# A change to a kernel

A Trainium2 kernel in Tile. Each change is traced through the code before it is run; then its result is given, and at the end why.

## The inputs

From the reference program:

~~~python
D_MODEL = 2048
BATCH = 1
SEQ = 256
DEPTH = 2
HEAD_DIM = 128
N_HEADS_TOTAL = D_MODEL // HEAD_DIM
N_FOX = N_HEADS_TOTAL // 2
N_DIFF = N_HEADS_TOTAL - N_FOX
FOX_WIDTH = N_FOX * HEAD_DIM
DIFF_WIDTH = N_DIFF * HEAD_DIM
MIX_WIDTH = FOX_WIDTH + DIFF_WIDTH
DIFF_QK_DIM = HEAD_DIM // 2
D_FF = 4 * D_MODEL
ROPE_THETA = 500000.0
ROT_DIM = DIFF_QK_DIM // 4
BLOCK_Q = 128
ALPHA = (2.0 * DEPTH) ** 0.25
BETA = (8.0 * DEPTH) ** -0.25
LN_EPS = 1e-5
RMS_EPS = 1e-5
ADA_SCALE = 0.5
_SIZES = [FOX_WIDTH, FOX_WIDTH, FOX_WIDTH, N_FOX, DIFF_WIDTH, DIFF_WIDTH, DIFF_WIDTH]
IN_COLS = sum(_SIZES)
_SPLITS = [int(v) for v in np.cumsum(_SIZES)[:-1]]
kernel_name = "hybrid_fox_diffattn_deepnorm_adaln"
_drawn_inputs = setup_inputs
def setup_inputs(seed: int = 0) -> dict:
    key = jax.random.key(seed)
    ks = jax.random.split(key, 20)
    f32 = jnp.float32
    x = jax.random.normal(ks[0], (BATCH, SEQ, D_MODEL), f32)
    c = jax.random.normal(ks[1], (BATCH, D_MODEL), f32)
    positions = jnp.broadcast_to(jnp.arange(SEQ, dtype=jnp.int32)[None, :], (BATCH, SEQ))
    w_ada = jax.random.normal(ks[2], (DEPTH, D_MODEL, 6 * D_MODEL), f32) * (ADA_SCALE * D_MODEL ** -0.5)
    b_ada = jax.random.normal(ks[3], (DEPTH, 6 * D_MODEL), f32) * 0.02
    col_scale = jnp.concatenate([
        jnp.ones((2 * FOX_WIDTH,), f32), jnp.full((FOX_WIDTH,), BETA, f32),
        jnp.ones((N_FOX + 2 * DIFF_WIDTH,), f32), jnp.full((DIFF_WIDTH,), BETA, f32)])
    w_in = jax.random.normal(ks[4], (DEPTH, D_MODEL, IN_COLS), f32) * (D_MODEL ** -0.5) * col_scale
    b_f = 2.0 + 0.5 * jax.random.normal(ks[5], (DEPTH, N_FOX), f32)
    lambda_q1 = jax.random.normal(ks[6], (DEPTH, DIFF_QK_DIM), f32) * 0.1
    lambda_k1 = jax.random.normal(ks[7], (DEPTH, DIFF_QK_DIM), f32) * 0.1
    lambda_q2 = jax.random.normal(ks[8], (DEPTH, DIFF_QK_DIM), f32) * 0.1
    lambda_k2 = jax.random.normal(ks[9], (DEPTH, DIFF_QK_DIM), f32) * 0.1
    subln_g = 1.0 + 0.02 * jax.random.normal(ks[10], (DEPTH, HEAD_DIM), f32)
    w_o = jax.random.normal(ks[11], (DEPTH, MIX_WIDTH, D_MODEL), f32) * (MIX_WIDTH ** -0.5) * BETA
    ln1_g = 1.0 + 0.02 * jax.random.normal(ks[12], (DEPTH, D_MODEL), f32)
    ln1_b = 0.02 * jax.random.normal(ks[13], (DEPTH, D_MODEL), f32)
    w_up = jax.random.normal(ks[14], (DEPTH, D_MODEL, D_FF), f32) * (D_MODEL ** -0.5)
    w_down = jax.random.normal(ks[15], (DEPTH, D_FF, D_MODEL), f32) * (D_FF ** -0.5) * BETA
    ln2_g = 1.0 + 0.02 * jax.random.normal(ks[16], (DEPTH, D_MODEL), f32)
    ln2_b = 0.02 * jax.random.normal(ks[17], (DEPTH, D_MODEL), f32)
    return {"x": x, "c": c, "positions": positions, "w_ada": w_ada, "b_ada": b_ada,
            "w_in": w_in, "b_f": b_f, "lambda_q1": lambda_q1, "lambda_k1": lambda_k1,
            "lambda_q2": lambda_q2, "lambda_k2": lambda_k2, "subln_g": subln_g,
            "w_o": w_o, "ln1_g": ln1_g, "ln1_b": ln1_b, "w_up": w_up, "w_down": w_down,
            "ln2_g": ln2_g, "ln2_b": ln2_b}
def setup_inputs(seed=0):
    import zlib
    import numpy as np
    out = dict(_drawn_inputs(seed))
    spreads = {}
    factors = {'b_f': 198.592,
     'lambda_q1': 39.584,
     'lambda_k1': 4.29,
     'lambda_q2': 7.972,
     'lambda_k2': 4.619,
     'subln_g': 8.0}
    for name, (base, spread) in spreads.items():
        noise = np.random.default_rng([zlib.crc32(name.encode()), seed]).standard_normal(out[name].shape)
        drawn = base * np.exp(spread * noise) if base else spread * noise
        out[name] = __import__('jax').numpy.asarray(drawn.astype(out[name].dtype))
    for name, factor in factors.items():
        out[name] = (out[name] * factor).astype(out[name].dtype)
    return out
~~~

## The kernel

This version passes the check below.

~~~python
import math
from contextlib import ExitStack
import numpy as np
import concourse.bass as bass
import concourse.tile as tile
from concourse import mybir
from concourse.masks import make_identity
from concourse._compat import with_exitstack
F32 = mybir.dt.float32
F32R = mybir.dt.float32r
I32 = mybir.dt.int32
AF = mybir.ActivationFunctionType
ALU = mybir.AluOpType
PSUM = bass.MemoryType.PSUM
P = 128
D = 2048
S = 256
NT = S // P
KT = D // P
DEPTH = 2
HD = 128
NF = 8
ND = 8
FW = NF * HD
DFF = 4 * D
GRP = 2048
ROT = 16
HALF = ROT // 2
THETA = 500000.0
ALPHA = (2.0 * DEPTH) ** 0.25
LN_EPS = 1e-5
RMS_EPS = 1e-5
BIG = 1e30
CW = 512
OFF_FQ, OFF_FK, OFF_FV = 0, FW, 2 * FW
OFF_FF = 3 * FW
OFF_DQ = OFF_FF + NF
OFF_DK = OFF_DQ + FW
OFF_DV = OFF_DK + FW
RAW_BUFS = 7
W_BUFS = 3
G_BUFS = 10
E1_BUFS = 8
E2_BUFS = 5
PASSES = [(0, 4), (4, 8), (8, 12), (12, 16)]
SKIP = 2
AHEAD = 10
TAIL = 12
OTAIL = 8
HOLD = 6
LEAD = 8
WAIT = ((50, 0), (40, 40))
GAP = 2
PREP = 3
STEP = ((2, 2), (2, 2))
RATES = ((0.8, 0.8, 1.0, 0.52, 1.2), (1.05, 0.83, 0.64, 0.17))
def lambda_init(layer):
    return 0.8 - 0.6 * math.exp(-0.3 * layer)
def short(v, bits):
    m, e = math.frexp(v)
    return math.ldexp(float(round(m * 2**bits)), e - bits)
@with_exitstack
def decoder(ctx: ExitStack, tc: tile.TileContext, x, c, positions, w_ada, b_ada, w_in, b_f,
            lambda_q1, lambda_k1, lambda_q2, lambda_k2, subln_g, w_o, ln1_g, ln1_b, w_up, w_down,
            ln2_g, ln2_b, out):
    nc = tc.nc
    const = ctx.enter_context(tc.tile_pool(name="const", bufs=1))
    big = ctx.enter_context(tc.tile_pool(name="big", bufs=1))
    wp = ctx.enter_context(tc.tile_pool(name="wp", bufs=1))
    gp = ctx.enter_context(tc.tile_pool(name="gp", bufs=1))
    sm = ctx.enter_context(tc.tile_pool(name="sm", bufs=2))
    psum = ctx.enter_context(tc.tile_pool(name="psum", bufs=4, space=PSUM))
    def bank():
        return psum.tile([P, 512], F32, tag="bank", name="bank", bufs=4)
    def mm():
        return psum.tile([P, 512], F32, tag="mm", name="mm", bufs=4)
    def g4(shape, name, dtype=F32):
        return gp.tile(shape, dtype, tag="g4", name=name, bufs=G_BUFS)
    def e1(shape, name, dtype=F32):
        return sm.tile(shape, dtype, tag="e1", name=name, bufs=E1_BUFS)
    def e2(shape, name):
        return sm.tile(shape, F32, tag="e2", name=name, bufs=E2_BUFS)
    crow = e1([KT, P], "crow")
    nc.sync.dma_start(crow, c.rearrange("b (a p) -> (b a) p", p=P))
    ident = const.tile([P, P], F32, name="ident")
    make_identity(nc, ident)
    pc = bank()
    nc.tensor.transpose(pc[:, 0:KT], crow, ident[0:KT, 0:KT])
    cact = const.tile([P, KT], F32, name="cact")
    nc.scalar.activation(cact, pc[:, 0:KT], AF.Silu)
    xacc = big.tile([P, NT, D], F32, name="xacc")
    ones = const.tile([P, P], F32, name="ones")
    nc.vector.memset(ones, 1.0)
    ones_r = const.tile([P, P], F32R, name="ones_r")
    nc.vector.tensor_copy(ones_r, ones)
    badaT = []
    for l in range(DEPTH):
        r1 = e1([96, P], "r1")
        nc.scalar.dma_start(r1, b_ada[l].rearrange("(a p) -> a p", p=P))
        pv = bank()
        nc.tensor.transpose(pv[:, 0:96], r1, ident[0:96, 0:96])
        bT = const.tile([P, 96], F32, name=f"badaT{l}")
        nc.vector.tensor_copy(bT, pv[:, 0:96])
        badaT.append(bT)
    def split_w(raw, a, b, into=None):
        if into is None:
            wh = wp.tile([P, a, b], F32R, tag="wh", name="wh", bufs=W_BUFS)
            wl = wp.tile([P, a, b], F32R, tag="wl", name="wl", bufs=W_BUFS)
        else:
            wh, wl = into
        nc.scalar.copy(wh, raw)
        nc.vector.tensor_sub(wl, raw, wh.bitcast(F32))
        return wh, wl
    def wload(src, a, b, into=None):
        raw = wp.tile([P, a, b], F32, tag="raw", name="raw", bufs=RAW_BUFS)
        nc.sync.dma_start(raw, src)
        return split_w(raw, a, b, into)
    def ada_add(acc, raw, kt, fresh):
        k = cact[:, kt:kt + 1]
        if fresh:
            nc.vector.tensor_scalar(acc, raw, k, None, ALU.mult)
        else:
            nc.vector.scalar_tensor_tensor(acc, raw, k, acc, ALU.mult, ALU.add)
    def ada_T(l, vec, kt0):
        acc = gp.tile([P, 2, CW], F32, tag="acc", name="acc", bufs=1)
        for kt in range(KT):
            raw = wp.tile([P, 2, CW], F32, tag="raw", name="rawa", bufs=RAW_BUFS)
            rows = w_ada[l, kt * P:(kt + 1) * P, :].rearrange("p (v n) -> p v n", n=D)
            nc.sync.dma_start(raw, rows[:, vec:vec + 2, kt0 * P:kt0 * P + CW])
            ada_add(acc, raw, kt, kt == 0)
            if kt < KT - 1:
                yield 1
        def finish():
            ps = bank()
            for f in range(8):
                nc.tensor.matmul(ps[:, f:f + 1], lhsT=acc[:, f // 4, (f % 4) * P:(f % 4 + 1) * P],
                                 rhs=ones[:, 0:1], start=True, stop=True)
            for i in range(2):
                s0 = (vec + i) * KT + kt0
                nc.vector.scalar_tensor_tensor(modT[l, vec + i][:, kt0:kt0 + 4], ps[:, 4 * i:4 * i + 4], float(i),
                                               badaT[l][:, s0:s0 + 4], ALU.add, ALU.add)
        pending[(l, vec, kt0)] = finish
        yield 1
    def ada_G(l, vec):
        gates[l, vec] = []
        for half in range(2):
            c0 = vec * D + half * 1024
            acc = gp.tile([P, 1024], F32, tag="acc", name="acc", bufs=1)
            nc.gpsimd.memset(acc, 0.0)
            nc.sync.dma_start(acc[0:1, :], b_ada[l:l + 1, c0:c0 + 1024])
            for kt in range(KT):
                raw = wp.tile([P, 1024], F32, tag="raw", name="rawa", bufs=RAW_BUFS)
                nc.sync.dma_start(raw, w_ada[l, kt * P:(kt + 1) * P, c0:c0 + 1024])
                ada_add(acc, raw, kt, False)
                if kt < KT - 1:
                    yield 1
            hi, lo = split_w(acc.unsqueeze(1), 1, 1024)
            g = g4([P, 1024], f"gate{l}_{vec}_{half}")
            gates[l, vec].append(g)
            def finish(g=g, hi=hi, lo=lo):
                for q in range(2):
                    qs = slice(q * CW, (q + 1) * CW)
                    ps = bank()
                    nc.tensor.matmul(ps, lhsT=ones_r, rhs=hi[:, 0, qs], start=True, stop=False)
                    nc.tensor.matmul(ps, lhsT=ones_r, rhs=lo[:, 0, qs], start=False, stop=True)
                    nc.scalar.activation(g[:, qs], ps, AF.Identity, bias=ones[:, 0:1])
            pending[(l, vec, "gate", half)] = finish
            yield 1
    modT = {}
    gates = {}
    ready = set()
    pending = {}
    side = []
    rate = [0.0, 0.0]
    later = []
    hold = [0]
    nop = lambda: None
    def want_mod(l, vec, kts=range(0, KT, 4)):
        for v in (vec, vec + 1):
            if (l, v) not in modT:
                modT[l, v] = const.tile([P, KT], F32, name=f"mod{l}_{v}")
        return [ada_T(l, vec, kt0) for kt0 in kts]
    def side_rate(per_block):
        rate[0] = per_block
    def settle(*keys):
        for k in keys or list(pending):
            if k in pending:
                pending.pop(k)()
                ready.add(k)
    def side_pop():
        settle()
        try:
            return next(side[0])
        except StopIteration:
            side.pop(0)
            return 0
    def side_step():
        rate[1] += rate[0]
        while rate[1] >= 1.0 and side:
            rate[1] -= side_pop()
        if not side:
            rate[1] = 0.0
    def side_flush():
        while side:
            side_pop()
        settle()
    def gate_part(key, half):
        side_until(key + ("gate", half))
        return gates[key][half]
    def side_until(*keys):
        while True:
            settle(*keys)
            if all(k in ready for k in keys):
                break
            side_pop()
    tasks = []
    count = [0]
    def spawn(gen, after=0):
        tasks.append([count[0] + after, gen])
    def run_tasks(now=None):
        for t in list(tasks):
            if t[0] <= count[0] or now:
                try:
                    t[0] = count[0] + next(t[1])
                except StopIteration:
                    tasks.remove(t)
    def finish_tasks():
        while tasks:
            run_tasks(True)
    def block(src, a, b, into=None):
        count[0] += 1
        run_tasks()
        settle()
        if hold[0] > 0:
            hold[0] -= 1
        else:
            side_step()
        if later:
            later.pop(0)()
        return wload(src, a, b, into)
    def mm3(o, hi, lo, wh, wl, start, stop):
        nc.tensor.matmul(o, lhsT=hi, rhs=wh, start=start, stop=False)
        nc.tensor.matmul(o, lhsT=hi, rhs=wl, start=False, stop=False)
        nc.tensor.matmul(o, lhsT=lo, rhs=wh, start=False, stop=stop)
    def proj(po, lhs, wrows, c0, kt0, kt1, first=True, last=True):
        for kb in range(kt0, kt1, 2):
            wh, wl = block(wrows(kb, 2, c0, CW), 2, CW)
            need_h(kb + AHEAD)
            for j in range(2):
                kt = kb + j
                for t in range(NT):
                    mm3(po[t], lhs(kt, 0, t), lhs(kt, 1, t), wh[:, j, :], wl[:, j, :],
                        first and kt == kt0, last and kt == kt1 - 1)
    def proj_tail(po, lhs, wrows, c0, kt0, kt1, done):
        room = big.tile([P, 4, 2, 2, CW], F32R, tag="hT", name="room")
        ws = []
        for i, kb in enumerate(range(kt0, kt1, 2)):
            ws.append(block(wrows(kb, 2, c0, CW), 2, CW, (room[:, i, 0], room[:, i, 1]) if i < 4 else None))
        for t in range(NT):
            for kt in range(kt0, kt1):
                wh, wl = ws[(kt - kt0) // 2]
                j = (kt - kt0) % 2
                mm3(po[t], lhs(kt, 0, t), lhs(kt, 1, t), wh[:, j, :], wl[:, j, :], False, kt == kt1 - 1)
            done(t)
    def rows_of(w):
        def f(kb, a, c0, n):
            return w[kb * P:(kb + a) * P, c0:c0 + n].rearrange("(a p) n -> p a n", p=P)
        return f
    mask = const.tile([P, 2, P], F32, name="mask")
    tri = const.tile([P, 2, P], F32, name="tri")
    sel = const.tile([4 * NF, NF], F32, name="sel")
    rowc = const.tile([4 * NF, 5], F32, name="rowc")
    mhalf = const.tile([P, 2], F32, name="mhalf")
    sinT = const.tile([P, NT, HALF], F32, name="sinT")
    cosT = const.tile([P, NT, HALF], F32, name="cosT")
    neglam, subg, bfb, lnT = [], [], [], []
    def constants():
        nc.gpsimd.memset(mhalf, -0.5)
        nc.gpsimd.memset(mask, 0.0)
        nc.gpsimd.affine_select(out=mask[:, 1, :], in_=mask[:, 1, :], compare_op=ALU.is_ge, fill=BIG,
                                base=0, pattern=[[-1, P]], channel_multiplier=1)
        nc.gpsimd.memset(tri, 1.0)
        nc.gpsimd.affine_select(out=tri[:, 0, :], in_=tri[:, 0, :], compare_op=ALU.is_ge, fill=0.0,
                                base=0, pattern=[[1, P]], channel_multiplier=-1)
        nc.gpsimd.memset(sel, 0.0)
        for i in range(4):
            nc.gpsimd.affine_select(out=sel, in_=sel, compare_op=ALU.not_equal, fill=1.0, base=-NF * i,
                                    pattern=[[-1, NF]], channel_multiplier=1)
        nc.gpsimd.memset(rowc, 1.0)
        for i in range(4):
            for base, sign in ((-NF * i, 1), (NF * (i + 1) - 1, -1)):
                nc.gpsimd.affine_select(out=rowc[:, i:i + 1], in_=rowc[:, i:i + 1], compare_op=ALU.is_ge,
                                        fill=0.0, base=base, pattern=[[0, 1]], channel_multiplier=sign)
        nc.gpsimd.affine_select(out=rowc[:, 4:5], in_=rowc[:, 4:5], compare_op=ALU.is_ge, fill=0.0,
                                base=-2 * NF, pattern=[[0, 1]], channel_multiplier=1)
        pos_i = const.tile([P, NT], I32, name="pos_i")
        nc.scalar.dma_start(pos_i, positions[0].rearrange("(t p) -> p t", p=P))
        pos_f = const.tile([P, NT], F32, name="pos_f")
        nc.vector.tensor_copy(pos_f, pos_i)
        inv_freq = np.float32(THETA) ** (-np.arange(0, ROT, 2, dtype=np.float32) / np.float32(ROT))
        shp = [P, NT, HALF]
        ang = const.tile(shp, F32, name="ang")
        for i in range(HALF):
            nc.vector.tensor_scalar(ang[:, :, i], pos_f, float(inv_freq[i]), None, ALU.mult)
        RND = 1.5 * 2.0**23
        turn = const.tile(shp, F32, name="turn")
        nc.vector.tensor_scalar(turn, ang, 1.0 / (2 * math.pi), None, ALU.mult)
        nc.vector.tensor_scalar(turn, turn, RND, None, ALU.add)
        nc.vector.tensor_scalar(turn, turn, -RND, None, ALU.add)
        th = const.tile(shp, F32, name="th")
        nc.vector.tensor_scalar(th, turn, RND * 2.0**11, None, ALU.add)
        nc.vector.tensor_scalar(th, th, -RND * 2.0**11, None, ALU.add)
        tl = const.tile(shp, F32, name="tl")
        nc.vector.tensor_sub(tl, turn, th)
        c1 = short(2 * math.pi, 11)
        c2 = short(2 * math.pi - c1, 11)
        c3 = 2 * math.pi - c1 - c2
        for part, coef in ((th, c1), (tl, c1), (th, c2), (tl, c2), (turn, c3)):
            nc.vector.scalar_tensor_tensor(ang, part, -coef, ang, ALU.mult, ALU.add)
        PI_IN = 3.1415925
        nc.vector.tensor_scalar(ang, ang, PI_IN, -PI_IN, ALU.min, ALU.max)
        nc.scalar.activation(sinT, ang, AF.Sin)
        nc.scalar.activation(cosT, ang, AF.Sin, scale=0.5)
        nc.vector.tensor_mul(cosT, cosT, cosT)
        nc.vector.tensor_scalar(cosT, cosT, -2.0, 1.0, ALU.mult, ALU.add)
        for l in range(DEPTH):
            dots = const.tile([P, 2], F32, name=f"dots{l}")
            for i, (a, b) in enumerate(((lambda_q1, lambda_k1), (lambda_q2, lambda_k2))):
                ta = e1([P, 64], "ta")
                tb = e1([P, 64], "tb")
                nc.scalar.dma_start(ta, a[l:l + 1, :].broadcast_to([P, 64]))
                nc.scalar.dma_start(tb, b[l:l + 1, :].broadcast_to([P, 64]))
                nc.vector.tensor_mul(ta, ta, tb)
                nc.vector.reduce_sum(dots[:, i:i + 1], ta, axis=mybir.AxisListType.X)
            ex = const.tile([P, 2], F32, name=f"ex{l}")
            nc.scalar.activation(ex, dots, AF.Exp)
            nl = const.tile([P, 1], F32, name=f"neglam{l}")
            nc.vector.tensor_sub(nl, ex[:, 1:2], ex[:, 0:1])
            nc.vector.tensor_scalar(nl, nl, -lambda_init(l), None, ALU.add)
            neglam.append(nl)
            sg = const.tile([P, 1], F32, name=f"subg{l}")
            nc.scalar.dma_start(sg, subln_g[l].rearrange("(p o) -> p o", o=1))
            nc.vector.tensor_scalar(sg, sg, 1.0 - lambda_init(l), None, ALU.mult)
            subg.append(sg)
            bf = const.tile([P, NF], F32, name=f"bf{l}")
            nc.scalar.dma_start(bf, b_f[l:l + 1, :].broadcast_to([P, NF]))
            bfb.append(bf)
            r2 = e1([64, P], "r2")
            for i, v in enumerate((ln1_g, ln1_b, ln2_g, ln2_b)):
                nc.scalar.dma_start(r2[i * KT:(i + 1) * KT], v[l].rearrange("(a p) -> a p", p=P))
            pv = bank()
            nc.tensor.transpose(pv[:, 0:64], r2, ident[0:64, 0:64])
            gT = const.tile([P, 64], F32, name=f"lnT{l}")
            nc.vector.tensor_copy(gT, pv[:, 0:64])
            lnT.append(gT)
    h_steps = [None, KT, KT]
    def need_h(upto):
        while h_steps[1] < min(upto, h_steps[2]):
            h_steps[1] = next(h_steps[0])
    def make_h(hT, A, B, kt0, kt1, coef=None):
        for k2 in range(kt0, kt1, 2):
            if coef is not None and k2 % 4 == 0:
                coef(k2)
            pt = bank().rearrange("p (a s) -> p a s", a=2)
            for j in range(2):
                for t in range(NT):
                    nc.tensor.transpose(pt[:, j, t * P:(t + 1) * P],
                                        xacc[:, t, (k2 + j) * P:(k2 + j + 1) * P], ident)
            h32 = e2([P, 2, S], "h32")
            for j in range(2):
                kt = k2 + j
                nc.scalar.activation(h32[:, j, :], pt[:, j, :], AF.Identity,
                                     bias=B[:, kt:kt + 1], scale=A[:, kt:kt + 1])
            nc.vector.tensor_copy(hT[:, k2:k2 + 2, 0, :], h32)
            nc.vector.tensor_sub(hT[:, k2:k2 + 2, 1, :], h32, hT[:, k2:k2 + 2, 0, :].bitcast(F32))
            yield k2 + 2
    def add_gated(po, key, ch, stats, last, tiles=range(NT)):
        g = gate_part(key, ch // 2)[:, (ch % 2) * CW:(ch % 2 + 1) * CW]
        cs = slice(ch * CW, (ch + 1) * CW)
        for t in tiles:
            tmp = e2([P, CW], "tmp")
            nc.vector.tensor_mul(tmp, po[t], g)
            nc.vector.tensor_add(xacc[:, t, cs], xacc[:, t, cs], tmp)
            if last:
                nc.vector.bn_stats(stats[:, t, ch, :], xacc[:, t, cs])
    def row_stats(stats, t):
        mv = sm.tile([P, 2], F32, tag="mv", name="mv")
        nc.vector.bn_aggr(mv, stats[:, t])
        ve = sm.tile([P, 1], F32, tag="ve", name="ve")
        nc.vector.tensor_scalar(ve, mv[:, 1:2], LN_EPS, None, ALU.add)
        rs = sm.tile([P, 1], F32, tag="rs", name="rs")
        nc.gpsimd.tensor_tensor(rs, ve, mhalf[:, 0:1], ALU.pow)
        return mv[:, 0:1], rs
    def normalize(t, q, mean, rs):
        xs = xacc[:, t, q * CW:(q + 1) * CW]
        nc.vector.tensor_scalar(xs, xs, mean, rs, ALU.subtract, ALU.mult)
    def norm_first(stats):
        ms = row_stats(stats, 0)
        for q in range(4):
            normalize(0, q, *ms)
    def norm_h(stats, A, B, coef, end=KT):
        ms = [None] + [row_stats(stats, t) for t in range(1, NT)]
        hT = big.tile([P, KT, 2, S], F32R, tag="hT", name="hT")
        def steps():
            for q in range(4):
                for t in range(1, NT):
                    normalize(t, q, *ms[t])
                yield from make_h(hT, A, B, q * 4, q * 4 + 4, coef)
        h_steps[:] = [steps(), 0, end]
        hold[0] = HOLD
        need_h(AHEAD)
        return hT
    def affine_later(g, b):
        def piece(ch):
            cs = slice(ch * CW, (ch + 1) * CW)
            gb = e2([P, CW], "gb")
            nc.sync.dma_start(gb, g[:, cs].broadcast_to([P, CW]))
            bb = e2([P, CW], "bb")
            nc.sync.dma_start(bb, b[:, cs].broadcast_to([P, CW]))
            for t in range(NT):
                xs = xacc[:, t, cs]
                nc.vector.scalar_tensor_tensor(xs, xs, ALPHA, gb, ALU.mult, ALU.mult)
                nc.vector.scalar_tensor_tensor(xs, bb, ALPHA, xs, ALU.mult, ALU.add)
        pieces = [lambda ch=ch: piece(ch) for ch in range(4)]
        return pieces
    def do_later(pieces, wait=4, every=2):
        later.extend([nop] * wait)
        for p in pieces:
            later.extend([p] + [nop] * every)
    def final_rows():
        res = []
        for ch in range(4):
            cs = slice(ch * CW, (ch + 1) * CW)
            gb = g4([P, 2, CW], "gbf")
            nc.sync.dma_start(gb[:, 0, :], ln2_g[DEPTH - 1:DEPTH, cs].broadcast_to([P, CW]))
            nc.sync.dma_start(gb[:, 1, :], ln2_b[DEPTH - 1:DEPTH, cs].broadcast_to([P, CW]))
            res.append(gb)
        return res
    def final(stats, t, gbs):
        mean, rs = row_stats(stats, t)
        for ch in range(4):
            cs = slice(ch * CW, (ch + 1) * CW)
            xs = xacc[:, t, cs]
            nc.vector.scalar_tensor_tensor(xs, xs, mean, gbs[ch][:, 0, :], ALU.subtract, ALU.mult)
            nc.vector.scalar_tensor_tensor(xs, xs, rs, gbs[ch][:, 1, :], ALU.mult, ALU.add)
            nc.sync.dma_start(out[0, t * P:(t + 1) * P, cs], xs)
    def split_out(dst, kt, src):
        nc.scalar.copy(dst[:, kt, 0, :], src)
        nc.vector.tensor_sub(dst[:, kt, 1, :], src, dst[:, kt, 0, :].bitcast(F32))
    def heads_T(raw, name):
        oT = g4([P, 4, S], name)
        for h2 in range(0, 4, 2):
            pt = bank().rearrange("p (a s) -> p a s", a=2)
            for j in range(2):
                for t in range(NT):
                    nc.tensor.transpose(pt[:, j, t * P:(t + 1) * P],
                                        raw[:, t, (h2 + j) * HD:(h2 + j + 1) * HD], ident)
            nc.scalar.copy(oT[:, h2:h2 + 2, :], pt)
        return oT
    def softmax_rows(ps, qt):
        nk = (qt + 1) * P
        m = mask[:, 1, :] if qt == 0 else mask.rearrange("p a k -> p (a k)")
        s = e1([P, S], "s")[:, 0:nk]
        mn = sm.tile([P, 1], F32, tag="mn", name="mn", bufs=4)
        nc.vector.tensor_tensor_reduce(s, ps, m, 1.0, 3.0e38, ALU.add, ALU.min, mn)
        su = sm.tile([P, 1], F32, tag="su", name="su", bufs=4)
        nc.scalar.activation(s, s, AF.Exp, bias=mn, scale=-1.0, accum_out=su)
        rs = sm.tile([P, 1], F32, tag="rs4", name="rs", bufs=4)
        nc.vector.reciprocal(rs, su)
        return s, rs
    def probs_T(p0, p1):
        pt = bank()
        nc.tensor.transpose(pt[:, 0:P], p0, ident)
        nc.tensor.transpose(pt[:, P:2 * P], p1[:, 0:P], ident)
        nc.tensor.transpose(pt[:, 2 * P:3 * P], p1[:, P:2 * P], ident)
        pT = sm.tile([P, 3 * P], F32, tag="pT", name="pT", bufs=2)
        nc.scalar.copy(pT, pt[:, 0:3 * P])
        return pT
    def fox_head(h, qT, kT, V, FL, FR, MX):
        j = h % 4
        ps = bank().rearrange("p (a s) -> p a s", a=2)
        pr = []
        for qt in range(NT):
            nk = (qt + 1) * P
            nc.tensor.matmul(ps[:, qt, 0:nk], lhsT=qT[:, j, qt * P:(qt + 1) * P], rhs=kT[:, j, 0:nk],
                             start=True, stop=False)
            nc.tensor.matmul(ps[:, qt, 0:nk], lhsT=FL[:, qt * P:(qt + 1) * P], rhs=FR[:, j, 0:nk],
                             start=False, stop=True)
        for qt in range(NT):
            p, rs = softmax_rows(ps[:, qt, 0:(qt + 1) * P], qt)
            nc.scalar.mul(p, p, rs)
            pr.append(p)
        yield GAP
        pT = probs_T(*pr)
        yield GAP
        po = bank()
        v = V[h // 4][:, :, (h % 4) * HD:(h % 4 + 1) * HD]
        nc.tensor.matmul(po[:, 0:S], lhsT=v[:, 0, :], rhs=pT[:, 0:S], start=True, stop=False)
        nc.tensor.matmul(po[:, P:S], lhsT=v[:, 1, :], rhs=pT[:, S:S + P], start=False, stop=True)
        split_out(MX, h, po[:, 0:S])
    def diff_head(l, h, qT, kT, V, MX):
        j = h % 4
        pss = [bank().rearrange("p (a s) -> p a s", a=2) for _ in range(2)]
        for qt in range(NT):
            nk = (qt + 1) * P
            for cc in range(2):
                rr = slice(cc * 64, cc * 64 + 64)
                nc.tensor.matmul(pss[cc][:, qt, 0:nk], lhsT=qT[rr, j, qt * P:(qt + 1) * P],
                                 rhs=kT[rr, j, 0:nk], start=True, stop=True)
        pr = []
        for qt in range(NT):
            nk = (qt + 1) * P
            p1, r1 = softmax_rows(pss[1][:, qt, 0:nk], qt)
            nc.vector.tensor_mul(r1, r1, neglam[l])
            nc.scalar.mul(p1, p1, r1)
            p0, r0 = softmax_rows(pss[0][:, qt, 0:nk], qt)
            nc.vector.scalar_tensor_tensor(p0, p0, r0, p1, ALU.mult, ALU.add)
            pr.append(p0)
        yield GAP
        pT = probs_T(*pr)
        yield GAP
        po = bank()
        v = V[h // 4][:, :, (h % 4) * HD:(h % 4 + 1) * HD]
        nc.tensor.matmul(po[:, 0:P], lhsT=pT[:, 0:P], rhs=v[:, 0, :], start=True, stop=True)
        nc.tensor.matmul(po[:, P:S], lhsT=pT[:, P:S], rhs=v[:, 0, :], start=True, stop=False)
        nc.tensor.matmul(po[:, P:S], lhsT=pT[:, S:S + P], rhs=v[:, 1, :], start=False, stop=True)
        ms = sm.tile([P, NT], F32, tag="ms", name="ms")
        o = e1([P, NT, HD], "o")
        for qt in range(NT):
            nc.scalar.activation(o[:, qt, :], po[:, qt * P:(qt + 1) * P], AF.Square, accum_out=ms[:, qt:qt + 1])
        nc.vector.tensor_scalar(ms, ms, 1.0 / HD, RMS_EPS, ALU.mult, ALU.add)
        ri = sm.tile([P, NT], F32, tag="ri", name="ri")
        nc.gpsimd.tensor_tensor(ri, ms, mhalf, ALU.pow)
        for qt in range(NT):
            nc.scalar.mul(o[:, qt, :], po[:, qt * P:(qt + 1) * P], ri[:, qt:qt + 1])
        yield GAP
        pt = bank()
        for qt in range(NT):
            nc.tensor.transpose(pt[:, qt * P:(qt + 1) * P], o[:, qt, :], ident)
        nc.scalar.mul(MX[:, h, 0, :], pt[:, 0:S], subg[l])
        nc.vector.scalar_tensor_tensor(MX[:, h, 1, :], pt[:, 0:S], subg[l], MX[:, h, 0, :].bitcast(F32),
                                       ALU.mult, ALU.subtract)
    def rope(raw):
        v = raw.rearrange("p t (c d) -> p t c d", d=64)
        x1, x2 = v[:, :, :, 0:HALF], v[:, :, :, HALF:ROT]
        cb = cosT.unsqueeze(2).broadcast_to([P, NT, 8, HALF])
        sb = sinT.unsqueeze(2).broadcast_to([P, NT, 8, HALF])
        t = [e1([P, NT, 8, HALF], f"rope{i}") for i in range(4)]
        nc.vector.tensor_mul(t[0], x1, cb)
        nc.vector.tensor_mul(t[1], x2, sb)
        nc.vector.tensor_mul(t[2], x2, cb)
        nc.vector.tensor_mul(t[3], x1, sb)
        nc.vector.tensor_sub(x1, t[0], t[1])
        nc.vector.tensor_add(x2, t[2], t[3])
    def forget(l, hT, res):
        raw = wp.tile([P, KT, NF], F32, tag="raw", name="fraw", bufs=RAW_BUFS)
        nc.sync.dma_start(raw, w_in[l, :, OFF_FF:OFF_FF + NF].rearrange("(a p) n -> p a n", p=P))
        wf = wp.tile([P, KT, 2 * NF], F32R, tag="wh", name="wf", bufs=W_BUFS)
        nc.scalar.copy(wf[:, :, 0:NF], raw)
        nc.vector.tensor_sub(wf[:, :, NF:2 * NF], raw, wf[:, :, 0:NF].bitcast(F32))
        pw = bank()
        for kt in range(KT):
            nc.tensor.matmul(pw[0:2 * NF], lhsT=wf[:, kt, :], rhs=hT[:, kt].rearrange("p a s -> p (a s)"),
                             start=kt == 0, stop=kt == KT - 1)
        zr = e2([2 * NF, 2, S], "zr")
        nc.scalar.copy(zr, pw[0:2 * NF].rearrange("p (a s) -> p a s", a=2))
        yield 1
        pf = bank()
        for t in range(NT):
            for a in range(2):
                nc.tensor.matmul(pf[:, t * NF:(t + 1) * NF], lhsT=zr[:, a, t * P:(t + 1) * P],
                                 rhs=sel[0:2 * NF, :], start=a == 0, stop=a == 1)
        shp = [P, NT, NF]
        z = sm.tile(shp, F32, tag="fz", name="z", bufs=1)
        nc.vector.tensor_add(z, pf[:, 0:NT * NF].rearrange("p (t n) -> p t n", t=NT),
                             bfb[l].unsqueeze(1).broadcast_to(shp))
        e = sm.tile(shp, F32, tag="fe", name="e", bufs=1)
        u = sm.tile(shp, F32, tag="fu", name="u", bufs=1)
        nc.vector.scalar_tensor_tensor(e, z, -1.0, z, ALU.mult, ALU.min)
        nc.scalar.activation(e, e, AF.Exp)
        nc.vector.tensor_scalar(u, e, 1.0, None, ALU.add)
        lf = sm.tile([P, NT, 4, NF], F32, tag="fl", name="lf", bufs=1)
        nc.scalar.activation(lf[:, :, 0, :], u, AF.Ln)
        nc.vector.tensor_scalar(u, u, -1.0, None, ALU.add)
        nc.vector.tensor_sub(e, e, u)
        nc.vector.tensor_add(e, e, lf[:, :, 0, :])
        nc.vector.tensor_scalar(z, z, 0.0, None, ALU.min)
        for i in range(4):
            nc.vector.tensor_sub(lf[:, :, i, :], z, e)
        R = 4 * NF
        yield 2
        pcum = bank()
        nc.tensor.matmul(pcum[0:R, 0:S], lhsT=lf[:, 0].rearrange("p a n -> p (a n)"),
                         rhs=tri.rearrange("p a k -> p (a k)"), start=True, stop=False)
        nc.tensor.matmul(pcum[0:R, P:S], lhsT=lf[:, 1].rearrange("p a n -> p (a n)"),
                         rhs=tri[:, 0, :], start=False, stop=True)
        fh = e1([R, S], "fh", F32R)
        nc.scalar.copy(fh, pcum[0:R, 0:S])
        fl = e1([R, S], "fl")
        nc.vector.tensor_sub(fl, pcum[0:R, 0:S], fh.bitcast(F32))
        tA = e1([R, S], "tA")
        nc.vector.tensor_scalar(tA, fh.bitcast(F32), rowc[:, 0:1], -1.0, ALU.mult, ALU.mult)
        tB = e1([R, S], "tB")
        nc.vector.tensor_scalar(tB, fl, rowc[:, 1:2], rowc[:, 4:5], ALU.mult, ALU.subtract)
        FL = sm.tile([R, S], F32R, tag="FL", name="FL", bufs=1)
        nc.vector.tensor_sub(FL, tA, tB)
        nc.vector.tensor_scalar(tA, fh.bitcast(F32), rowc[:, 2:3], rowc[:, 0:1], ALU.mult, ALU.add)
        nc.vector.tensor_scalar(tB, fl, rowc[:, 3:4], rowc[:, 1:2], ALU.mult, ALU.add)
        FG = sm.tile([R, S], F32, tag="FG", name="FG", bufs=1)
        nc.vector.tensor_add(FG, tA, tB)
        res.extend((FL, FG))
    def mixer(l, hT, gate_key, stats, passes, done):
        wr = rows_of(w_in[l])
        def lhs(kt, part, t):
            return hT[:, kt, part, t * P:(t + 1) * P]
        cols = ([(f"dv{i}", OFF_DV + i * CW, None) for i in range(2)]
                + [(f"d{n}{g}", o + g * CW, s) for g in range(2)
                   for n, o, s in (("q", OFF_DQ, -float(HD // 2) ** -0.5), ("k", OFF_DK, None))]
                + [(f"fv{i}", OFF_FV + i * CW, None) for i in range(2)]
                + [(f"f{n}{g}", o + g * CW, s) for g in range(2)
                   for n, o, s in (("q", OFF_FQ, -float(HD) ** -0.5), ("k", OFF_FK, None))])
        where = {name: (c0, s) for name, c0, s in cols}
        part = {}
        early = None
        if len(passes) > 1:
            early = big.tile([P, 4, NT, CW], F32, tag="hm", name="early", bufs=2)
        def slot(name):
            if early is not None and name in ("dq0", "dk0", "dq1", "dk1"):
                return early[:, ("dq0", "dk0", "dq1", "dk1").index(name)]
            return g4([P, NT, CW], name)
        def chunk(name, kt0=None, kt1=None, hold=False):
            if kt0 is None:
                kt0, kt1 = (passes[-1][0] if name in part or name in held else 0), KT
            c0, scale = where[name]
            fresh = name not in held
            po = [mm() for _ in range(NT)] if fresh else held.pop(name)
            proj(po, lhs, wr, c0, kt0, kt1, fresh, not hold)
            if hold:
                held[name] = po
                return None
            if name not in part:
                r = part[name] = slot(name)
                for t in range(NT):
                    if scale is None:
                        nc.scalar.copy(r[:, t, :], po[t])
                    else:
                        nc.scalar.mul(r[:, t, :], po[t], scale)
            else:
                r = part[name]
                for t in range(NT):
                    if scale is None:
                        nc.vector.tensor_add(r[:, t, :], po[t], r[:, t, :])
                    else:
                        nc.vector.scalar_tensor_tensor(r[:, t, :], po[t], scale, r[:, t, :], ALU.mult, ALU.add)
            return r
        held = {}
        names = [name for name, _, _ in cols[:len(cols) - SKIP]]
        for i, (kt0, kt1, before) in enumerate(passes):
            before()
            if i < len(passes) - 1:
                first = list(held)
                rest = [n for n in names if n not in held]
                tail = rest[-2:] if i < len(passes) - 2 else names[:2]
                for name in first + [n for n in rest if n not in tail] + tail:
                    chunk(name, kt0, kt1, name in tail)
        side_rate(RATES[l][0])
        V = [chunk(f"dv{i}") for i in range(2)]
        need_h(KT)
        fg = []
        spawn(forget(l, hT, fg))
        def prep(raw, rot, name, res):
            if rot:
                rope(raw)
            yield PREP
            res.append(heads_T(raw, name))
        def pair(kind, g, rot):
            qk = []
            for n in ("q", "k"):
                raw = chunk(f"{kind}{n}{g}")
                spawn(prep(raw, rot, f"{kind}{n}T", qk))
                run_tasks()
            return qk
        def diff_later(h, qk, V):
            yield from diff_head(l, h, *qk, V, MXd)
        def fox_later(h, qk, V, FR):
            yield from fox_head(h, *qk, V, fg[0], FR[0], MXf)
        def fr_later(g, res):
            FR = g4([4 * NF, 4, S], "FR", F32R)
            nc.vector.tensor_mul(FR, fg[1].unsqueeze(1).broadcast_to([4 * NF, 4, S]),
                                 sel[:, g * 4:g * 4 + 4].unsqueeze(2).broadcast_to([4 * NF, 4, S]))
            res.append(FR)
            yield 0
        MXd = MXf = None
        for g in range(2):
            qk = pair("d", g, True)
            if g == 0:
                MXd = big.tile([P, 8, 2, S], F32R, tag="hm", name="MXd", bufs=2)
            side_rate(RATES[l][1])
            for i in range(4):
                spawn(diff_later(g * 4 + i, qk, V), PREP + 1 + i * STEP[0][g])
        V = [chunk(f"fv{i}") for i in range(2)]
        for g in range(2):
            FR = []
            qk = pair("f", g, False)
            spawn(fr_later(g, FR))
            if g == 0:
                MXf = big.tile([P, 8, 2, S], F32R, tag="hm", name="MXf", bufs=2)
            for i in range(4):
                spawn(fox_later(g * 4 + i, qk, V, FR), PREP + 1 + i * STEP[1][g])
        def lhs_o(kt, part, t):
            return (MXf if kt < 8 else MXd)[:, kt % 8, part, t * P:(t + 1) * P]
        side_rate(RATES[l][2])
        wo = rows_of(w_o[l])
        def finish(ch, po, t):
            add_gated(po, gate_key, ch, stats, True, [t])
            done(t)
        for chs in ((0, 1), (2,), (3,)):
            pos = [[mm() for _ in range(NT)] for _ in chs]
            final_ch = chs == (3,)
            for kt0 in (8, 0):
                if kt0 == 0:
                    finish_tasks()
                for ch, po in zip(chs, pos):
                    end = kt0 + 8 - (OTAIL if final_ch and kt0 == 0 else 0)
                    proj(po, lhs_o, wo, ch * CW, kt0, end, kt0 == 8, kt0 == 0 and not final_ch)
            if final_ch:
                proj_tail(pos[0], lhs_o, wo, 3 * CW, 8 - OTAIL, 8, lambda t: finish(3, pos[0], t))
            else:
                for ch, po in zip(chs, pos):
                    add_gated(po, gate_key, ch, stats, True)
    def mlp(l, hT, gate_key, stats, done, halves, pieces):
        wu = rows_of(w_up[l])
        def up(c0, kt0, kt1):
            pu = [mm(), mm(), bank(), bank()]
            for kb in range(kt0, kt1, 2):
                wh, wl = block(wu(kb, 2, c0, CW), 2, CW)
                need_h(kb + AHEAD)
                for j in range(2):
                    kt = kb + j
                    for f in range(4):
                        cs = slice(f * P, (f + 1) * P)
                        nc.tensor.matmul(pu[f], lhsT=wh[:, j, cs], rhs=hT[:, kt].rearrange("p a s -> p (a s)"),
                                         start=kt == kt0, stop=False)
                        nc.tensor.matmul(pu[f][:, 0:S], lhsT=wl[:, j, cs], rhs=hT[:, kt, 0, :],
                                         start=False, stop=kt == kt1 - 1)
            return pu
        def up_narrow(c0, kt0, kt1):
            pu = [mm().rearrange("p (f s) -> p f s", f=2) for _ in range(2)]
            for kb in range(kt0, kt1, 2):
                wh, wl = block(wu(kb, 2, c0, CW), 2, CW)
                need_h(kb + AHEAD)
                for j in range(2):
                    kt = kb + j
                    for f in range(4):
                        cs = slice(f * P, (f + 1) * P)
                        o = pu[f // 2][:, f % 2, :]
                        nc.tensor.matmul(o, lhsT=wh[:, j, cs], rhs=hT[:, kt, 0, :],
                                         start=kt == kt0 and f % 2 == 0, stop=False)
                        nc.tensor.matmul(o, lhsT=wh[:, j, cs], rhs=hT[:, kt, 1, :], start=False, stop=False)
                        nc.tensor.matmul(o, lhsT=wl[:, j, cs], rhs=hT[:, kt, 0, :], start=False,
                                         stop=kt == kt1 - 1 and f % 2 == 1)
            return pu
        def up_out(pu, Hs, fs, part=None):
            for f2 in range(0, 4, 2):
                t2 = e2([P, 2, S], "t2")
                if part is None:
                    for i in range(2):
                        nc.scalar.copy(t2[:, i, :], pu[f2 + i][:, S:2 * S])
                        nc.vector.tensor_add(t2[:, i, :], pu[f2 + i][:, 0:S], t2[:, i, :])
                    nc.vector.scalar_tensor_tensor(t2, t2, 0.0, t2, ALU.max, ALU.mult)
                else:
                    nc.vector.tensor_add(t2, pu[f2 // 2], part[:, f2:f2 + 2, :])
                    nc.scalar.activation(t2, t2, AF.Relu)
                    nc.scalar.activation(t2, t2, AF.Square)
                H = Hs[fs // 2]
                f0 = (fs % 2) * 4 + f2
                nc.scalar.copy(H[:, f0:f0 + 2, 0, :], t2)
                nc.vector.tensor_sub(H[:, f0:f0 + 2, 1, :], t2, H[:, f0:f0 + 2, 0, :].bitcast(F32))
        ysum = []
        parts = {}
        NG = DFF // GRP
        for g in range(NG):
            Hs = [big.tile([P, 8, 2, S], F32R, tag="hm", name="Hs", bufs=2) for _ in range(2)]
            sets = range(GRP // CW)
            if g == 0 and halves is not None:
                for fs in range(LEAD):
                    part = g4([P, 4, S], "part")
                    for i, p in enumerate(up_narrow(fs * CW, 0, 8)):
                        nc.scalar.copy(part[:, 2 * i:2 * i + 2, :], p)
                    parts[fs] = part
                halves()
                side_rate(RATES[l][3])
                do_later(pieces, WAIT[1][0])
            elif g == 0:
                do_later(pieces, WAIT[1][1])
            if g == NG - 1:
                for ch in range(4):
                    for t in range(NT):
                        later.extend([nop, lambda ch=ch, t=t: add_gated(
                            {t: ysum[ch][:, t, :]}, gate_key, ch, stats, False, [t]), nop])
            for fs in sets:
                c0 = g * GRP + fs * CW
                early = parts.pop(c0 // CW, None)
                up_out(up(c0, 0, KT) if early is None else up_narrow(c0, 8, KT), Hs, fs, early)
            def lhs(kt, part, t):
                return Hs[kt // 8][:, kt % 8, part, t * P:(t + 1) * P]
            wd = rows_of(w_down[l, g * GRP:(g + 1) * GRP, :])
            last = g == NG - 1
            for ch in range(4):
                po = [mm() for _ in range(NT)]
                tail = last and ch == 3
                proj(po, lhs, wd, ch * CW, 0, KT - TAIL if tail else KT, True, not tail)
                if tail:
                    def finish(t):
                        add_gated(po, gate_key, ch, stats, True, [t])
                        done(t)
                    proj_tail(po, lhs, wd, ch * CW, KT - TAIL, KT, finish)
                elif last:
                    add_gated(po, gate_key, ch, stats, True)
                elif g == 0:
                    y = g4([P, NT, CW], "ysum")
                    for t in range(NT):
                        nc.scalar.copy(y[:, t, :], po[t])
                    ysum.append(y)
                else:
                    for t in range(NT):
                        nc.vector.tensor_add(ysum[ch][:, t, :], po[t], ysum[ch][:, t, :])
    def coeffs(l, vec, ln):
        ll, i = ln
        g, b = lnT[ll][:, i * KT:(i + 1) * KT], lnT[ll][:, (i + 1) * KT:(i + 2) * KT]
        A = sm.tile([P, KT], F32, tag="A", name="A")
        B = sm.tile([P, KT], F32, tag="B", name="B")
        def coef(k0):
            side_until((l, vec, k0))
            ks = slice(k0, k0 + 4)
            nc.vector.tensor_mul(A[:, ks], g[:, ks], modT[l, vec + 1][:, ks])
            nc.vector.tensor_mul(B[:, ks], b[:, ks], modT[l, vec + 1][:, ks])
            nc.vector.tensor_add(B[:, ks], B[:, ks], modT[l, vec][:, ks])
        return A, B, coef
    def new_stats():
        return sm.tile([P, NT, 4, 6], F32, tag="stats", name="stats")
    hT = big.tile([P, KT, 2, S], F32R, tag="hT", name="hT")
    def x_rows(a, b):
        for t in range(NT):
            nc.sync.dma_start(xacc[:, t, a * P:b * P], x[0, t * P:(t + 1) * P, a * P:b * P])
        yield (b - a) / 4
    def alpha_x(t, a, b):
        nc.scalar.mul(xacc[:, t, a * P:b * P], xacc[:, t, a * P:b * P], ALPHA)
    def first_pass(i):
        a, b = PASSES[i]
        if i == 0:
            side.extend([x_rows(a, b)] + want_mod(0, 0, [a]))
            side_pop()
            constants()
        side_flush()
        h_steps[:] = [make_h(hT, modT[0, 1], modT[0, 0], a, b), a, b]
        need_h(a + AHEAD)
        for t in range(NT):
            later.extend([nop, nop, nop, nop, lambda t=t: alpha_x(t, a, b)])
        if i + 1 < len(PASSES):
            n = PASSES[i + 1]
            side.extend([x_rows(*n)] + want_mod(0, 0, [n[0]]))
            side_rate(4.5 * (n[1] - n[0]) / ((12 - SKIP) * (b - a) / 2))
        else:
            side.append(ada_G(0, 2))
            side.extend(want_mod(0, 3))
    for l in range(DEPTH):
        stats = new_stats()
        if l == 0:
            passes = [(a, b, lambda i=i: first_pass(i)) for i, (a, b) in enumerate(PASSES)]
        else:
            side.extend(want_mod(l, 3))
            hT = norm_h(old, *coeffs(l, 0, (l - 1, 2)))
            do_later(affine_later(ln2_g[l - 1:l], ln2_b[l - 1:l]), WAIT[0][0])
            passes = [(0, KT, nop)]
        mixer(l, hT, (l, 2), stats, passes, lambda t: norm_first(stats) if t == 0 else None)
        early_up = l == 0
        hT = norm_h(stats, *coeffs(l, 3, (l, 0)), 8 if early_up else KT)
        def halves():
            h_steps[2] = KT
            need_h(8 + AHEAD)
        old = new_stats()
        if l + 1 < DEPTH:
            side.extend([ada_G(l, 5)] + want_mod(l + 1, 0) + [ada_G(l + 1, 2)])
            after = lambda t: norm_first(old) if t == 0 else None
        else:
            side.append(ada_G(l, 5))
            rows = []
            def after(t):
                if t == 0:
                    rows.extend(final_rows())
                final(old, t, rows)
        side_rate(RATES[l][4 if early_up else 3])
        mlp(l, hT, (l, 5), old, after, halves if early_up else None, affine_later(ln1_g[l:l + 1], ln1_b[l:l + 1]))
_INS = ["x", "c", "positions", "w_ada", "b_ada", "w_in", "b_f", "lambda_q1", "lambda_k1", "lambda_q2",
        "lambda_k2", "subln_g", "w_o", "ln1_g", "ln1_b", "w_up", "w_down", "ln2_g", "ln2_b"]
def kernel(**inputs):
    import concourse.bacc as bacc
    from concourse.bass_utils import run_bass_kernel_spmd
    nc = bacc.Bacc("TRN2", target_bir_lowering=False, num_devices=1)
    arrays, args = {}, []
    for name in _INS:
        a = np.ascontiguousarray(inputs[name])
        arrays[f"in_{name}_dram"] = a
        args.append(nc.dram_tensor(f"in_{name}_dram", a.shape, mybir.dt.from_np(a.dtype),
                                   kind="ExternalInput").ap())
    args.append(nc.dram_tensor("out_0_dram", (1, S, D), F32, kind="ExternalOutput").ap())
    with tile.TileContext(nc) as tc:
        decoder(tc, *args)
    r = run_bass_kernel_spmd(nc, [arrays], core_ids=[0])
    return r.results[0]["out_0_dram"]
~~~

## The check

Each version is built for the chip and then run in the instruction-level simulator with its race detector on. The run must end, and the outputs must be finite and agree with the reference within bounds. A version can fail by a data race, a semaphore race, a deadlock, NaN or inf, wrong values, a read of memory that it has not written, or a refusal by the build. The simulator fills memory that was never written with NaN and refuses most reads of bytes that still belong to an earlier tile. Tile gives a tile its slot at its first write; tiles of one tag take their slots in the order in which the code first writes them, while other ready work may be reordered; a deadlock over slots is found when the kernel is built. The race detector takes semaphore waits and drains, with what follows from them, as order. Queue order serves between TensorE's matmuls and transposes, except in the row-tile case below; on another engine it does not order a compute instruction's write after an earlier compute instruction's read, whatever the distance. It also counts as data races, when nothing orders them, two engines on one PSUM bank and 32-partition quadrant, reads included; two matmuls from different row tiles of one tiling mode into one bank and quadrant; and two Pool instructions in which different Q7 cores both read or both write the same 16 partitions, the cores being counted from each operand's start partition. A wait on an engine's compute instruction covers its earlier compute instructions. Most reads of SBUF or PSUM bytes last written under another tensor's name are refused, padding included.

## Change 1, to the kernel above

~~~diff
--- before.py
+++ after.py
@@ -48,6 +48,8 @@
 TAIL = 12
 OTAIL = 8
 HOLD = 6
+FIRST = 1.0
+GPOS = 2
 LEAD = 8
 WAIT = ((50, 0), (40, 40))
 GAP = 2
@@ -182,6 +184,8 @@
         return [ada_T(l, vec, kt0) for kt0 in kts]
     def side_rate(per_block):
         rate[0] = per_block
+    def there(key):
+        return key in ready or key in pending
     def settle(*keys):
         for k in keys or list(pending):
             if k in pending:
@@ -245,7 +249,7 @@
     def proj(po, lhs, wrows, c0, kt0, kt1, first=True, last=True):
         for kb in range(kt0, kt1, 2):
             wh, wl = block(wrows(kb, 2, c0, CW), 2, CW)
-            need_h(kb + AHEAD)
+            need_h(kb + AHEAD, kb + 2)
             for j in range(2):
                 kt = kb + j
                 for t in range(NT):
@@ -353,9 +357,11 @@
             gT = const.tile([P, 64], F32, name=f"lnT{l}")
             nc.vector.tensor_copy(gT, pv[:, 0:64])
             lnT.append(gT)
-    h_steps = [None, KT, KT]
-    def need_h(upto):
+    h_steps = [None, KT, KT, None]
+    def need_h(upto, must=0):
         while h_steps[1] < min(upto, h_steps[2]):
+            if h_steps[1] >= must and h_steps[1] % 4 == 0 and not there(h_steps[3] + (h_steps[1],)):
+                break
             h_steps[1] = next(h_steps[0])
     def make_h(hT, A, B, kt0, kt1, coef=None):
         for k2 in range(kt0, kt1, 2):
@@ -398,7 +404,7 @@
         ms = row_stats(stats, 0)
         for q in range(4):
             normalize(0, q, *ms)
-    def norm_h(stats, A, B, coef, end=KT):
+    def norm_h(stats, A, B, coef, key, end=KT):
         ms = [None] + [row_stats(stats, t) for t in range(1, NT)]
         hT = big.tile([P, KT, 2, S], F32R, tag="hT", name="hT")
         def steps():
@@ -406,9 +412,9 @@
                 for t in range(1, NT):
                     normalize(t, q, *ms[t])
                 yield from make_h(hT, A, B, q * 4, q * 4 + 4, coef)
-        h_steps[:] = [steps(), 0, end]
+        h_steps[:] = [steps(), 0, end, key]
         hold[0] = HOLD
-        need_h(AHEAD)
+        need_h(AHEAD, 2)
         return hT
     def affine_later(g, b):
         def piece(ch):
@@ -665,7 +671,7 @@
                     chunk(name, kt0, kt1, name in tail)
         side_rate(RATES[l][0])
         V = [chunk(f"dv{i}") for i in range(2)]
-        need_h(KT)
+        need_h(KT, KT)
         fg = []
         spawn(forget(l, hT, fg))
         def prep(raw, rot, name, res):
@@ -734,7 +740,7 @@
             pu = [mm(), mm(), bank(), bank()]
             for kb in range(kt0, kt1, 2):
                 wh, wl = block(wu(kb, 2, c0, CW), 2, CW)
-                need_h(kb + AHEAD)
+                need_h(kb + AHEAD, kb + 2)
                 for j in range(2):
                     kt = kb + j
                     for f in range(4):
@@ -748,7 +754,7 @@
             pu = [mm().rearrange("p (f s) -> p f s", f=2) for _ in range(2)]
             for kb in range(kt0, kt1, 2):
                 wh, wl = block(wu(kb, 2, c0, CW), 2, CW)
-                need_h(kb + AHEAD)
+                need_h(kb + AHEAD, kb + 2)
                 for j in range(2):
                     kt = kb + j
                     for f in range(4):
@@ -836,7 +842,7 @@
             nc.vector.tensor_mul(A[:, ks], g[:, ks], modT[l, vec + 1][:, ks])
             nc.vector.tensor_mul(B[:, ks], b[:, ks], modT[l, vec + 1][:, ks])
             nc.vector.tensor_add(B[:, ks], B[:, ks], modT[l, vec][:, ks])
-        return A, B, coef
+        return A, B, coef, (l, vec)
     def new_stats():
         return sm.tile([P, NT, 4, 6], F32, tag="stats", name="stats")
     hT = big.tile([P, KT, 2, S], F32R, tag="hT", name="hT")
@@ -846,24 +852,25 @@
         yield (b - a) / 4
     def alpha_x(t, a, b):
         nc.scalar.mul(xacc[:, t, a * P:b * P], xacc[:, t, a * P:b * P], ALPHA)
+    def first_steps():
+        for a, b in PASSES:
+            for upto in make_h(hT, modT[0, 1], modT[0, 0], a, b, lambda kt: side_until((0, 0, kt))):
+                if upto == b:
+                    for t in range(NT):
+                        later.extend([nop, nop, lambda t=t: alpha_x(t, a, b)])
+                yield upto
     def first_pass(i):
         a, b = PASSES[i]
         if i == 0:
-            side.extend([x_rows(a, b)] + want_mod(0, 0, [a]))
+            for r in PASSES:
+                side.extend([x_rows(*r)] + want_mod(0, 0, range(*r, 4)))
+            mods = want_mod(0, 3)
+            side.extend(mods[:GPOS] + [ada_G(0, 2)] + mods[GPOS:])
             side_pop()
             constants()
-        side_flush()
-        h_steps[:] = [make_h(hT, modT[0, 1], modT[0, 0], a, b), a, b]
-        need_h(a + AHEAD)
-        for t in range(NT):
-            later.extend([nop, nop, nop, nop, lambda t=t: alpha_x(t, a, b)])
-        if i + 1 < len(PASSES):
-            n = PASSES[i + 1]
-            side.extend([x_rows(*n)] + want_mod(0, 0, [n[0]]))
-            side_rate(4.5 * (n[1] - n[0]) / ((12 - SKIP) * (b - a) / 2))
-        else:
-            side.append(ada_G(0, 2))
-            side.extend(want_mod(0, 3))
+            h_steps[:] = [first_steps(), 0, KT, (0, 0)]
+            side_rate(FIRST)
+        need_h(a + AHEAD, a + 2)
     for l in range(DEPTH):
         stats = new_stats()
         if l == 0:
@@ -878,7 +885,7 @@
         hT = norm_h(stats, *coeffs(l, 3, (l, 0)), 8 if early_up else KT)
         def halves():
             h_steps[2] = KT
-            need_h(8 + AHEAD)
+            need_h(8 + AHEAD, 10)
         old = new_stats()
         if l + 1 < DEPTH:
             side.extend([ada_G(l, 5)] + want_mod(l + 1, 0) + [ada_G(l + 1, 2)])
~~~

### Trace

1. The diff, hunk by hunk.
 - `FIRST`, `GPOS`: two Python constants.
 - `there(key)`: a test on `ready`/`pending`; emits nothing.
 - `proj`, `up`, `up_narrow`: `need_h(kb + AHEAD, kb + 2)`, affecting when hT pieces are written.
 - `need_h`, `h_steps`: fourth entry is a key; may break at multiples of 4.
 - `norm_h`, `coeffs`: pass the key; first call is `need_h(AHEAD, 2)`.
 - `mixer`: `need_h(KT, KT)`.
 - `first_steps`/`first_pass`: one generator for all four ranges; all side work is queued at pass 0 without a `side_flush`. Touches xacc, hT, modT, tags acc/raw/wh/wl/bank/g4/e2.
 - `halves`: `need_h(8 + AHEAD, 10)`.

2. Start of pass 0. `side` becomes x_rows(0,4), ada_T(0,0,0), x_rows(4,8), ada_T(0,0,4), x_rows(8,12), ada_T(0,0,8), x_rows(12,16), ada_T(0,0,12), two of want_mod(0,3), ada_G(0,2), the other two. `side_pop()` issues the DMA of xacc columns 0..3. `need_h(10, 2)`: position 0 is below must, so the generator runs; its lambda calls `side_until((0, 0, 0))`, which pops 16 ada_T steps and settles, writing modT[0,0] and modT[0,1] columns 0..3 before `make_h` reads them. Position 2 is not a multiple of 4, so it goes on to 4. At 4, `there((0,0,4))` is false: break.

3. Suspicion: does `lambda t=t: alpha_x(t, a, b)` scale the wrong columns? Here a and b are locals of the generator and are read late, so they change once the generator enters its next range. Six entries (nop, nop, alpha, twice) are queued when position reaches b. A block pops one entry, so alphas run at the third and sixth following blocks. The question is how soon the generator is resumed.

4. Counting blocks. Pass 0 has 10 names with 2 blocks each, blocks 1..20. With rate 1.0, block 1 exhausts ada_T(0,0,0) (value 0) and pops x_rows(4,8), whose value is (8-4)/4 = 1. Blocks 2..17 do the 16 steps of ada_T(0,0,4). Until block 17, `there((0,0,4))` is false, and must is at most 4, so `need_h` breaks every time. Alphas for (0,4) run at blocks 3 and 6, while the generator still stands at its yield with a, b = 0, 4. Correct for the first range.

5. Middle ranges. At block 17 the key is pending, so position goes 4, 6, 8 (upto is 10 there), settling in `side_until`. At 8 the key (0,0,8) is absent: break. Entries are popped at blocks 18..23. x_rows(8,12) is block 18 and ada_T(0,0,8) takes blocks 19..34. Pass 1 enters at block 21 with `need_h(14, 6)`: 8 >= 6, key absent, break. Pass 1's largest must is 8. The generator resumes at block 34, after the alphas at 20 and 23 with (4,8). At block 34, kb is 6, upto 16, and position reaches 12; alphas run at 37 and 40.

6. Last range. x_rows(12,16) is block 35 and ada_T(0,0,12) takes 36..51. Pass 2 starts at block 41 with must 10, position 12; its largest must is 12. At block 51 position goes 12, 14, 16. Alphas run at 54 and 57; `h_steps[1]` equals KT, so the generator is never resumed and a, b stay 12, 16. The late binding is real, but the block counts keep every alpha in its own range. Each alpha follows its transposes in code, which Tile orders.

7. Does any matmul read hT before it is written? `proj` reads kt = kb and kb+1; must is kb+2, and `h_steps[1] >= must` guards the break. `up` and `up_narrow` are the same. In `halves`, must 10 forces position past 8, then `up_narrow(c0, 8, KT)` forces the rest. `forget` reads all of hT after `need_h(KT, KT)`. In the early MLP `h_steps[2]` is 8 and kt goes only to 7.

8. Keys. `coeffs` returns `(l, vec)` fourth; `norm_h(stats, *coeffs(...), 8 if early_up else KT)` binds key and then end. `h_steps[3] + (h_steps[1],)` is (l, vec, kt0), exactly the key `ada_T` stores. Every forced `side_until` has its generator in `side` or already done, so no pop of an empty list arises.

9. Single `acc` slot. `side_pop` calls `settle()` before `next`, so the finish reading acc is written before the next generator's first write. wh/wl: hi/lo from `ada_G` wait for finish at most until the next block's `settle()`, that is at most one further wh of 3. In a tail of six blocks, four go to `room`, two to wh; with one hi the total is 3.

10. Tag g4 (10 slots) and the later gate. After block 51: 9 side steps by block 60, then 36 blocks at 0.8 give 28.8, then 1.0 per block in w_o. The first gate needs step 48 and comes near block 107, after `finish_tasks()` at block 104. The attention peak is dv0, dv1, fv0, fv1, fq0, fk0 plus the four dqT/dkT tiles: 10, without gates. Later qT/kT come at block 81 and on, after diff head 3 of group 0 started at block 78 and so read dq0T and dk0T. `add_gated` for ch 2 forces the second gate through `gate_part`. In the MLP, 8 parts and 2 gates would make at most 10; before the 4 ysum tiles, 4 parts are read out, again at most 10.

11. Affine pieces scale xacc in place. They wait 50 or 40 blocks, while must completes hT in at most 8 blocks of the first chunk (4 after `halves`). No transposed column is scaled too early.

12. PSUM: a delayed finish and `make_h` use tag bank, while held sums keep tag mm, at most 4 tiles. Different tags give different banks; the Trainium skill says `first_mm` clears bits only within the bank it writes, so interleaving on TensorE does not disturb the held groups. The new order adds no operand form: the instructions are the passing ones, moved.

13. Layer 1 side work runs about 8 steps ahead of before; gates (1,2) are consumed in order, and both are live during attention either way, so the peak count does not grow.

14. Weighing. No fault is met. The riskiest place is the late-bound `alpha_x(t, a, b)`; `if h_steps[1] >= must and h_steps[1] % 4 == 0 and not there(...)`: break, with 17 blocks between resumptions against 6 queue entries, closes it. The forecast is that the version passes.

Verdict before the run: it passes the check (chance of passing: 88 in 100).

### Result

The version passed the check.

## Why change 1 passed

A near version deadlocked:

~~~text
DeadlockException: Deadlock detected!
Tile dkT_2349 (needed by I-2355, InstTensorCopy from kernel.py::463) is waiting for a slot of tag 'g4' of pool 'gp' (bufs=10); all of that tag's slots are held by dkT_2138, dqT_2053, dqT_2244, dv0_367, dv1_415, fk0_905, fq0_859, fv0_647, fv1_694, gate0_2_0_2073.
Tile wh_3505 (needed by I-3507, InstTensorCopy from kernel.py::112) is waiting for a slot of tag 'wh' (without tag= or offset=, a tile's tag is its name) of pool 'wp' (bufs=3); all of that tag's slots are held by wh_3202, wh_3450, wh_3471.
[cut]
~~~

From that version to this one:

~~~diff
--- before.py
+++ after.py
@@ -50,4 +50,5 @@
 HOLD = 6
 FIRST = 1.0
+GPOS = 2
 LEAD = 8
 WAIT = ((50, 0), (40, 40))
@@ -864,6 +865,6 @@
             for r in PASSES:
                 side.extend([x_rows(*r)] + want_mod(0, 0, range(*r, 4)))
-            side.append(ada_G(0, 2))
-            side.extend(want_mod(0, 3))
+            mods = want_mod(0, 3)
+            side.extend(mods[:GPOS] + [ada_G(0, 2)] + mods[GPOS:])
             side_pop()
             constants()
~~~

The tightest place is tag `g4`, `G_BUFS = 10`. In the last pass dv0, dv1, fv0, fv1, fq0 and fk0 hold six slots. By block 75 the q and k tiles of both differential groups add four: ten, before any gate. Group 0's pair stays live until head 3 reads it at block 78.

`side.extend(mods[:GPOS] + [ada_G(0, 2)] + mods[GPOS:])` puts 32 `ada_T` steps ahead of the gate, so step 48 after block 51 falls at block 107, after `finish_tasks()` at block 104, and `finish` first writes the gate one block later.

The near version ran `side.append(ada_G(0, 2))` first. Nine steps fit by block 60 and seven more at 0.8 by block 69, so `finish` writes the gate at block 70, between dqT (69) and dkT (71). Its message lists exactly that: six partial sums, dqT_2053, dkT_2138, dqT_2244 and gate0_2_0_2073, with dkT_2349 as the eleventh. The gate is read only in w_o, and the heads that would free group 0's pair come later in code. The `wh` wait likely follows from that block.

The rule, from the check's slot statement and the message: same-tag tiles are first written in code order, and a first write that comes while every slot of the tag is held by tiles whose last reads come later in code deadlocks the build if those reads in turn depend on that write or on work that waits behind it; other ready work may be reordered.

On a chip. No chip run of this version is shown, and a pass in the simulator leaves that open.

The trace in hindsight. The forecast was right. Step 10 decided it: its peak of 10 "without gates" and the first gate "near block 107" both recount correctly. Steps 4 to 6 also recount: resumptions at blocks 17, 34 and 51, alphas at 3 and 6, 20 and 23, 37 and 40, 54 and 57. Step 14 named the late-bound `alpha_x` as riskiest; the near run shows that `g4` was the place with no slot to spare. Step 13's "about 8 steps ahead" was not derived, so it is a guess. The pass settles the slot doubts of steps 9, 10 and 13 for this order; the near version has the order of `GPOS = 0` and deadlocked, and no run of another value is shown.

To carry over. When a change reorders background work that ends in a long-lived tile, find the block of that tile's first write and count the tag's live tiles there, up to the block where the next reader frees one.
